# A change to a kernel

A Trainium2 kernel in Tile for eight cores. Each change is traced through the code before it is run; then its result is given, and at the end why.

## The inputs

From the reference program:

~~~python
D_MODEL = 1024
BATCH = 1
SEQ = 1024
DEPTH = 1
CHUNK = 64
EPS = 1e-6
CONV_CH = D_MODEL
CONV_WIDTH = 31
SGU_CH = D_MODEL
SGU_GROUPS = 8
SGU_GROUP_CH = SGU_CH // SGU_GROUPS
SGU_BLOCK = 128
IN_WIDTH = 2 * CONV_CH + 2 * SGU_CH + 2 * D_MODEL
PEER_HEADS = 8
PEER_N_KEYS = 128
PEER_N_EXPERTS = PEER_N_KEYS * PEER_N_KEYS
PEER_TOPK = 16
PEER_D_KEY = 256
PEER_D_HALF = PEER_D_KEY // 2
PEER_TOKEN_BLOCK = 128
kernel_name = "hybrid_conv_sgu_peer_adaln_block"
_drawn_inputs = setup_float32
def setup_float32(seed: int = 0) -> dict:
    key = jax.random.key(0)
    ks = jax.random.split(key, 24)
    f32 = jnp.float32
    L, D = DEPTH, D_MODEL
    def nrm(k, shape, scale):
        return jax.random.normal(k, shape, f32) * scale
    return {
        "x": nrm(ks[0], (BATCH, SEQ, D), 1.0),
        "c": nrm(ks[1], (BATCH, D), 1.0),
        "w_ada": nrm(ks[2], (L, D, 6 * D), 0.5 * D ** -0.5),
        "b_ada": nrm(ks[3], (L, 6 * D), 0.01),
        "g_norm1": 1.0 + nrm(ks[4], (L, D), 0.02),
        "w_in": nrm(ks[5], (L, D, IN_WIDTH), D ** -0.5),
        "conv_dw_w": nrm(ks[6], (L, CONV_WIDTH, CONV_CH), CONV_WIDTH ** -0.5),
        "conv_dw_b": nrm(ks[7], (L, CONV_CH), 0.01),
        "conv_ln_g": 1.0 + nrm(ks[8], (L, CONV_CH), 0.02),
        "conv_ln_b": nrm(ks[9], (L, CONV_CH), 0.01),
        "w_conv_out": nrm(ks[10], (L, CONV_CH, D), CONV_CH ** -0.5),
        "sgu_ln_g": 1.0 + nrm(ks[11], (L, SGU_CH), 0.02),
        "sgu_ln_b": nrm(ks[12], (L, SGU_CH), 0.01),
        "w_spatial": nrm(ks[13], (L, SGU_GROUPS, SGU_BLOCK, SGU_BLOCK), SGU_BLOCK ** -0.5),
        "b_spatial": 1.0 + nrm(ks[14], (L, SGU_GROUPS, SGU_BLOCK), 0.02),
        "w_sgu_out": nrm(ks[15], (L, SGU_CH, D), SGU_CH ** -0.5),
        "w_out": nrm(ks[16], (L, D, D), D ** -0.5),
        "g_norm2": 1.0 + nrm(ks[17], (L, D), 0.02),
        "w_query": nrm(ks[18], (L, D, PEER_HEADS * PEER_D_KEY), D ** -0.5),
        "sub_keys": nrm(ks[19], (L, PEER_HEADS, 2, PEER_N_KEYS, PEER_D_HALF), PEER_D_HALF ** -0.5),
        "expert_u": nrm(ks[20], (L, PEER_N_EXPERTS, D), D ** -0.5),
        "expert_v": nrm(ks[21], (L, PEER_N_EXPERTS, D), 1.0),
        "g_final": 1.0 + nrm(ks[22], (D,), 0.02),
    }
def setup_float32(seed=0):
    import zlib
    import numpy as np
    out = dict(_drawn_inputs(seed))
    spreads = {}
    factors = {'g_norm1': 3.98,
     'conv_dw_b': 64.0,
     'conv_ln_g': 200.0,
     'conv_ln_b': 200.0,
     'sgu_ln_g': 99.017,
     'sgu_ln_b': 200.0,
     'b_spatial': 85.835,
     'g_final': 22.046,
     'g_norm2': 46.895}
    for name, (base, spread) in spreads.items():
        noise = np.random.default_rng([zlib.crc32(name.encode()), seed]).standard_normal(out[name].shape)
        drawn = base * np.exp(spread * noise) if base else spread * noise
        out[name] = jnp.asarray(drawn.astype(out[name].dtype))
    for name, factor in factors.items():
        out[name] = (out[name] * factor).astype(out[name].dtype)
    return out
def setup_inputs():
    return {k: jnp.asarray(v).astype(jnp.bfloat16) for k, v in setup_float32(0).items()}
~~~

## The kernel

This version passes the check below. Parts that the changes do not touch are left out, as marked.

~~~python
from concourse import mybir
import concourse.bass as bass
from concourse.masks import make_identity
from concourse.kernels.custom_comms.mesh import tile_mesh_einops_device
BF = mybir.dt.bfloat16
F32 = mybir.dt.float32
U32 = mybir.dt.uint32
ALU = mybir.AluOpType
ACT = mybir.ActivationFunctionType
AX = mybir.AxisListType
EIGHT = ("core_a", "core_b", "hbm")
GROUPS = [list(range(8))]
EPS = 1e-6
DVE_TAPS = 17
ND = 96
NS = 32
STEPS = 32
PT = 48
GT = 7
GS = 10
SPANS = ((0, 48, 64), (48, 32, 0), (80, 16, 0), (96, 32, 32))
def input_shard_spec():
    return {
        "conv_dw_w": (None, None, EIGHT),
        "conv_dw_b": (None, EIGHT),
    }
def kernel(tc, ins, outs):
    nc = tc.nc
    V, S, T = nc.vector, nc.scalar, nc.tensor
    pid = nc.sync.partition_id()
    def a2a(out, in_, pattern):
        tile_mesh_einops_device(tc, out, in_, rearrange=pattern, replica_groups=GROUPS)
    def gather(out, in_, pattern):
        tile_mesh_einops_device(tc, out, in_, repeat=pattern, replica_groups=GROUPS)
    with tc.sbuf_pool(name="sb", bufs=1) as pool, tc.psum_pool(name="ps", bufs=1) as pp, \
            tc.manual_schedule(engines={mybir.EngineType.PE, mybir.EngineType.SP, mybir.EngineType.DVE, mybir.EngineType.Activation, mybir.EngineType.Pool}):
        def t2(shape, dtype=BF, name="t2"):
            return pool.tile(shape, dtype, name=name, tag="t2k", bufs=8)
        def t4(shape, dtype=F32, name="t4"):
            return pool.tile(shape, dtype, name=name, tag="t4k", bufs=4)
        def mm(shape, dtype=F32, name="mm"):
            return pp.tile(shape, dtype, name=name, tag="mm", bufs=6)
        def sm(shape, dtype=F32, name="sm"):
            return pp.tile(shape, dtype, name=name, tag="sm", bufs=2)
        def keep(shape, dtype, name):
            return pool.tile(shape, dtype, name=name)
        ident = keep([128, 128], BF, "ident")
# ... lines 48 to 58 left out
        nc.gpsimd.memset(mhalf[:], -0.5)
        def rsqrt(out, in_, scale=1.0):
            n, f = out.shape
            V.tensor_scalar(out=out, in0=in_, scalar1=scale, scalar2=EPS, op0=ALU.mult, op1=ALU.add)
            nc.gpsimd.tensor_tensor(out=out, in0=out, in1=mhalf[0:n, 0:f], op=ALU.pow)
# ... lines 64 to 67 left out
        DEP = mybir.DependencyInfo(mybir.DependencyClass.Sync, mybir.DependencyReason.DATA)
        def load(out, in_, after=None):
            d = nc.sync.dma_start(out=out, in_=in_)
            if after is not None:
                tc.add_manual_dep(d.ins, after.ins.name, DEP, reason="keep the exchange's path free")
            if len(issued) >= 4:
                tc.add_manual_dep(d.ins, issued[-4].ins.name, DEP, reason="pace the loads")
            issued.append(d)
        def rows(eng, tile_, dst, ap, n):
            eng.dma_start(out=tile_[dst:dst + n, :], in_=ap.rearrange("o (r c) -> (o r) c", c=128))
        rows(nc.sync, cr, 0, ins["c"][:, :], 8)
        rows(S, br, 0, ins["g_norm1"][:, :], 8)
        xt = pool.tile([128, 8, 1024], BF, name="xt", tag="s16a")
        wada = pool.tile([128, 8, 768], BF, name="wada", tag="wada")
        wav = ins["w_ada"][0].rearrange("(k p) c -> p k c", p=128)
        win = pool.tile([128, 6, 8, 128], BF, name="win", tag="gr0")
        wiv = ins["w_in"][0].rearrange("(k p) (s g c) -> p s k g c", p=128, s=6, g=8)
        def load_x(i, eng_load):
            eng_load(xt[:, i, :], ins["x"][0, i * 128:(i + 1) * 128, :])
        def load_win(s_, eng_load):
            eng_load(win[:, s_], wiv[:, s_, :, bass.ds(pid, 1), :].rearrange("p k o c -> p k (o c)"))
        def plain(o, i):
            nc.sync.dma_start(out=o, in_=i)
# ... lines 91 to 101 left out
        UT = pool.tile([128, 8, 2048], BF, name="UT", tag="s32u")
        sgu = pool.tile([128, 8, 1024], BF, name="sgu", tag="s32q")
# ... lines 104 to 111 left out
        S.activation(out=th[:], in_=cv[:], func=ACT.Tanh, scale=0.5)
        cs = keep([128, 8], F32, "cs")
        V.scalar_tensor_tensor(out=cs[:], in0=th[:], scalar=1.0, in1=cv[:], op0=ALU.add, op1=ALU.mult)
        c2 = keep([128, 8, 2], BF, "c2")
        V.tensor_scalar(out=c2[:, :, 0], in0=cs[:], scalar1=0.5, scalar2=None, op0=ALU.mult)
        V.scalar_tensor_tensor(out=c2[:, :, 1], in0=cs[:], scalar=0.5, in1=c2[:, :, 0], op0=ALU.mult, op1=ALU.subtract)
        ssq = keep([128, 8], F32, "ssq")
        rr = keep([128, 8], F32, "rr")
        def stats(i, act):
            junk = UT[:, i, 0:1024]
            if act:
                S.activation(out=junk, in_=xt[:, i, :], func=ACT.Square, accum_out=ssq[:, i:i + 1])
            else:
                V.scalar_tensor_tensor(out=junk, in0=xt[:, i, :], scalar=1.0, in1=xt[:, i, :],
                                       op0=ALU.mult, op1=ALU.mult, accum_out=ssq[:, i:i + 1])
        def diag(qt):
            cl = slice(2 * qt, 2 * qt + 2)
            nc.gpsimd.tensor_scalar(out=rr[:, cl], in0=ssq[:, cl], scalar1=1.0 / 1024, scalar2=EPS, op0=ALU.mult, op1=ALU.add)
            nc.gpsimd.tensor_tensor(out=rr[:, cl], in0=rr[:, cl], in1=mhalf[:, 0:2], op=ALU.pow)
            for i in (2 * qt, 2 * qt + 1):
                nc.gpsimd.tensor_scalar(out=dr[:, i, :], in0=ident[:], scalar1=rr[:, i:i + 1], scalar2=None, op0=ALU.mult)
        nT = pool.tile([128, 8, 1024], BF, name="nT", tag="s16b")
        def xhat_mm(qt):
            res = []
            for h in range(4):
                ps = mm([128, 2, 256], name="xps")
                for k in (0, 1):
                    for i in range(2):
                        T.matmul(ps[:, k, i * 128:(i + 1) * 128], lhsT=xt[:, 2 * qt + i, (2 * h + k) * 128:(2 * h + k + 1) * 128],
                                 rhs=dr[:, 2 * qt + i, :], start=True, stop=True)
                res.append(ps)
            return res
        def xhat_out(qt, pss):
            for k in (0, 2, 1, 3, 4, 6, 5, 7):
                dst = nT[:, k, qt * 256:(qt + 1) * 256]
                ps = pss[k // 2][:, k % 2, :]
                if k // 2 % 2 == 0:
                    S.activation(out=dst, in_=ps, func=ACT.Identity, scale=sc1[:, k:k + 1], bias=modT[:, k:k + 1])
                else:
                    V.tensor_scalar(out=dst, in0=ps, scalar1=sc1[:, k:k + 1], scalar2=modT[:, k:k + 1],
                                    op0=ALU.mult, op1=ALU.add)
        modT = keep([128, 48], F32, "modT")
        modb = keep([128, 6], F32, "modb")
        def modulation(j0, nj):
            mps = sm([128, nj, 2], name="mps")
            for j in range(nj):
                for k in range(8):
                    T.matmul(mps[:, j, :], lhsT=wada[:, k, (j0 + j) * 128:(j0 + j + 1) * 128], rhs=c2[:, k, :],
                             start=(k == 0), stop=(k == 7))
            return mps
        def modulation_out(mps, j0, nj):
            ml = keep([128, nj], F32, "modl%d" % j0)
            V.tensor_reduce(out=ml[:], in_=mps[:], axis=AX.X, op=ALU.add)
            V.tensor_tensor(out=modb[:, j0:j0 + nj], in0=ml[:], in1=vc[:, 8 + j0:8 + j0 + nj], op=ALU.add)
        def modulation_send(j0, nj):
            gather(modT[:, 8 * j0:8 * (j0 + nj)].rearrange("p (r j) -> p r j", r=8), modb[:, j0:j0 + nj], "R p j -> S p R j")
# ... lines 168 to 202 left out
        uring = pool.tile([128, 6, 1024], BF, name="uring", tag="wada")
        uraw = []
        euv = ins["expert_u"].rearrange("o (r i p) d -> (o r) i p d", r=8, p=128)
        def load_u(n):
            for i in range(len(uraw), min(len(uraw) + n, done_u[0] + 6, 16)):
                u_ = uring[:, i % 6, :]
                load(u_, euv[bass.ds(pid, 1), i].rearrange("o p d -> (o p) d"))
                uraw.append(u_)
        done_u = [0]
        def u_transposes(n, pick=lambda i: True, hold=False):
            held = []
            for i in range(done_u[0], min(done_u[0] + n, 16)):
                load_u(i + 1 - len(uraw) if i >= len(uraw) else 0)
                ps = sm([128, 8, 128], BF, name="ups")
                for k in range(8):
                    T.transpose(ps[:, k, :], uraw[i][:, k * 128:(k + 1) * 128], ident[:])
                held.append((i, ps, pick(i)))
                if not hold:
                    u_out(held)
                    held = []
                done_u[0] += 1
            return held
        def u_out(held):
            for i, ps, act in held:
                if act:
                    S.activation(out=UT[:, :, i * 128:(i + 1) * 128], in_=ps[:], func=ACT.Copy)
                else:
                    V.tensor_copy(UT[:, :, i * 128:(i + 1) * 128], ps[:])
        wcs = pool.tile([128, 2, 8, 1024], BF, name="wcs", tag="s32w")
# ... lines 232 to 234 left out
        V.scalar_tensor_tensor(out=sc1[:], in0=modT[:, 8:16], scalar=1.0, in1=vc[:, 0:8], op0=ALU.add, op1=ALU.mult)
# ... lines 236 to 239 left out
        def pT(s_, hf):
            ps = mm([128, 512], name="pps")
            for k in range(8):
                T.matmul(ps[:], lhsT=win[:, s_, k, :], rhs=nT[:, k, hf * 512:(hf + 1) * 512], start=(k == 0), stop=(k == 7))
            return ps
        def pq(s_, qt):
            ps = mm([128, 256], name="pq")
            for k in range(8):
                T.matmul(ps[:], lhsT=win[:, s_, k, :], rhs=nT[:, k, qt * 256:(qt + 1) * 256], start=(k == 0), stop=(k == 7))
            return ps
        def zgate(qt):
            pg = pq(1, qt)
            return pg
        def ztanh(pg):
            tg = t2([128, 256], F32, name="tg")
            S.activation(out=tg[:], in_=pg[:], func=ACT.Tanh, scale=0.5)
            return tg
        def zval(qt, tg):
            pv = pq(0, qt)
            V.scalar_tensor_tensor(out=zp[:, 30 + qt * 256:30 + (qt + 1) * 256], in0=tg[:], scalar=1.0, in1=pv[:],
                                   op0=ALU.add, op1=ALU.mult)
        acc = t4([128, 1024], F32, name="acc")
        first = 31 - DVE_TAPS
        def dve_taps(pairs):
            for hf, k in pairs:
                ah = acc[:, hf * 512:(hf + 1) * 512]
                src = zp[:, k + hf * 512:k + hf * 512 + 512]
                if k == first:
                    V.tensor_scalar(out=ah, in0=src, scalar1=dwh[:, k:k + 1], scalar2=dwb, op0=ALU.mult, op1=ALU.add)
                else:
                    V.scalar_tensor_tensor(out=ah, in0=src, scalar=dwh[:, k:k + 1], in1=ah, op0=ALU.mult, op1=ALU.add)
# ... lines 271 to 294 left out
        V.tensor_scalar(out=dwh[:], in0=vt[:, 0:31], scalar1=0.5, scalar2=None, op0=ALU.mult)
# ... lines 296 to 327 left out
        S.activation(out=vt[:, 32:64], in_=vps2[:], func=ACT.Copy)
# ... lines 329 to 337 left out
        def conv_mm(hf):
            ps = mm([128, 512], name="cps")
            for k in range(first):
                T.matmul(ps[:], lhsT=dg[:, k, :], rhs=zp[:, k + hf * 512:k + hf * 512 + 512], start=(k == 0), stop=(k == first - 1))
            return ps
        zs = t2([128, 8, 128], name="zs")
        def conv_out(hf, ps):
            V.tensor_tensor(out=zs[:].rearrange("p a b -> p (a b)")[:, hf * 512:(hf + 1) * 512], in0=ps[:],
                            in1=acc[:, hf * 512:(hf + 1) * 512], op=ALU.add)
# ... lines 347 to 356 left out
        V.bn_aggr(out=mv[:], in_=st6[:])
# ... lines 358 to 362 left out
        V.tensor_scalar(out=vh[:], in0=vflat, scalar1=mv[:, 0:1], scalar2=vrs[:], op0=ALU.subtract, op1=ALU.mult)
        V.tensor_tensor(out=vh[:], in0=vh[:], in1=gB, op=ALU.mult)
        vl = t2([128, 1024], name="vl")
        V.tensor_tensor(out=vl[:], in0=vh[:], in1=bB, op=ALU.add)
# ... lines 367 to 370 left out
        S.activation(out=wsT[:], in_=wps[:], func=ACT.Copy)
# ... lines 372 to 375 left out
        S.activation(out=xoT[:], in_=xps[:], func=ACT.Copy)
# ... lines 377 to 379 left out
        V.tensor_scalar(out=g1h[:], in0=modT[:, 16:24], scalar1=0.5, scalar2=None, op0=ALU.mult)
        V.scalar_tensor_tensor(out=sc2[:], in0=modT[:, 32:40], scalar=1.0, in1=gn2, op0=ALU.add, op1=ALU.mult)
        zr = t2([128, 8, 128], name="zr")
        wo = pool.tile([128, 8, 1024], BF, name="wo", tag="s16a")
        wov = ins["w_out"][0].rearrange("(k p) c -> p k c", p=128)
        gs_ = pool.tile([128, 8, 2, 128], BF, name="gs_", tag="t4k", bufs=4)
        for s_ in (4, 5):
            for hf in range(2):
                ps = pT(s_, hf)
                S.activation(out=gs_[:, 4 * hf:4 * hf + 4, s_ - 4, :], in_=ps[:].rearrange("p (a b) -> p a b", a=4),
                             func=ACT.Tanh, scale=0.5)
            if s_ == 4:
                for q in range(8):
                    load(wo[:, q:q + 1], wov[:, q:q + 1])
        gr = pool.tile([128, 8, 2, 128], BF, name="gr", tag="t4k", bufs=4)
        a2a(zr[:], zs[:], "R p S f -> S p R f")
        a2a(gr[:].rearrange("p r s f -> p r (s f)"), gs_[:].rearrange("p r s f -> p r (s f)"), "R p S f -> S p R f")
        identf = keep([128, 128], F32, "identf")
        V.tensor_copy(identf[:], ident[:])
        gt = t2([128, 8, 128], name="gt")
        for q in range(2):
            ps = mm([128, 4, 128], name="mixps")
            for i in range(4):
                g = 4 * q + i
                T.matmul(ps[:, i, :], lhsT=vl[:, g * 128:(g + 1) * 128], rhs=wsT[:, g, :], start=True, stop=True)
            mx = t2([128, 4, 128], name="mx")
            V.tensor_tensor(out=mx[:], in0=ps[:], in1=bsB.rearrange("p (g i) -> p g i", g=8)[:, 4 * q:4 * q + 4, :], op=ALU.add)
            got_gt = V.tensor_tensor(out=gt[:, 4 * q:4 * q + 4, :], in0=mx[:], in1=ur[:, 4 * q:4 * q + 4, :], op=ALU.mult)
        u_transposes(2)
        held = u_transposes(1, hold=True)
        zq = t2([128, 8, 128], name="zq")
        S.activation(out=zq[:, 0:4, :], in_=zr[:, 0:4, :], func=ACT.Square)
        V.tensor_tensor(out=zq[:, 4:8, :], in0=zr[:, 4:8, :], in1=zr[:, 4:8, :], op=ALU.mult)
        u_out(held)
        S.activation(out=warm[:], in_=mhalf[:, 0:1], func=ACT.Silu)
# ... lines 415 to 417 left out
        wq = pool.tile([128, 8, 2048], BF, name="wq", tag="s32q")
# ... lines 419 to 424 left out
        for k in range(8):
            T.matmul(sps[:, 1:2], lhsT=zq[:, k, :], rhs=ones[:, 0:1], start=(k == 0), stop=(k == 7))
        mu = keep([128, 2], F32, "mu")
        V.tensor_copy(mu[:], sps[:])
        var = keep([128, 1], F32, "var")
        V.scalar_tensor_tensor(out=var[:], in0=mu[:, 0:1], scalar=mu[:, 0:1], in1=mu[:, 1:2], op0=ALU.mult, op1=ALU.subtract)
        V.tensor_scalar(out=var[:], in0=var[:], scalar1=0.0, scalar2=None, op0=ALU.min)
        rs = keep([128, 1], F32, "rs")
        rsqrt(rs[:], var[:], -1.0)
        dz = t2([128, 2, 128], F32, name="dz")
        V.tensor_scalar(out=dz[:, 0, :], in0=identf[:], scalar1=mu[:, 0:1], scalar2=rs[:], op0=ALU.mult, op1=ALU.mult)
        S.activation(out=dz[:, 1, :], in_=identf[:], func=ACT.Copy, scale=rs[:])
        mb = t4([128, 8, 128], F32, name="mb")
        def proj(q, w, src):
            ps = mm([128, 4, 128], name="prj")
            for i in range(4):
                for k in range(8):
                    T.matmul(ps[:, i, :], lhsT=w[:, k, (4 * q + i) * 128:(4 * q + i + 1) * 128], rhs=src[:, k, :],
                             start=(k == 0), stop=(k == 7))
            return ps
        pb = [proj(0, wcs[:, 1], gt)]
        bps = mm([128, 2, 128], name="bps")
        T.matmul(bps[:], lhsT=onef[:], rhs=dz[:], start=True, stop=True)
        pb.append(proj(1, wcs[:, 1], gt))
        held = u_transposes(2, lambda i: False, hold=True)
# ... lines 450 to 464 left out
        S.activation(out=warm[:], in_=mhalf[:, 0:1], func=ACT.Gelu_apprx_tanh)
# ... lines 466 to 496 left out
        held = u_transposes(2, hold=True)
# ... lines 498 to 501 left out
        V.tensor_copy(r2s[:], rps[:])
        r2 = keep([128, 1], F32, "r2")
        rsqrt(r2[:], r2s[:])
        u_out(held)
        u_transposes(1)
        dn = t2([128, 128], F32, name="dn")
        V.tensor_scalar(out=dn[:], in0=identf[:], scalar1=r2[:], scalar2=None, op0=ALU.mult)
        nps = mm([128, 128], name="nps")
        T.matmul(nps[:], lhsT=onef[:], rhs=dn[:], start=True, stop=True)
        held = u_transposes(1, hold=True)
        n2f = t4([128, 8, 128], F32, name="n2f")
        n2 = t2([128, 8, 128], name="n2")
        for q in range(4):
            kk = slice(2 * q, 2 * q + 2)
            V.tensor_tensor(out=n2f[:, kk, :], in0=hT[:, kk, :], in1=nps[:].unsqueeze(1).to_broadcast([128, 2, 128]), op=ALU.mult)
            for k in (2 * q, 2 * q + 1):
                if k not in (3, 5, 7):
                    S.activation(out=n2[:, k, :], in_=n2f[:, k, :], func=ACT.Identity, scale=sc2[:, k:k + 1], bias=modT[:, 24 + k:25 + k])
                else:
                    V.tensor_scalar(out=n2[:, k, :], in0=n2f[:, k, :], scalar1=sc2[:, k:k + 1], scalar2=modT[:, 24 + k:25 + k],
                                    op0=ALU.mult, op1=ALU.add)
        u_out(held)
        n2a = pool.tile([128, 8, 8, ND], BF, name="n2a", tag="s16b")
        gather(n2a[:], n2[:, :, 0:ND], "R p k t -> S p R k t")
        n2x = t2([128, 8, 4, NS], name="n2x")
        nc.gpsimd.tensor_copy(n2x[:], n2[:, :, ND:128].unsqueeze(2).to_broadcast([128, 8, 4, NS]))
        key = pool.tile([128, 16, 128], U32, name="key", tag="s16a")
        keyf = key[:].bitcast(F32)
        def scores(q, qT):
            ss = mm([128, 4, 128], name="scps")
            for i in range(4):
                T.matmul(ss[:, i, :], lhsT=qT[:, i, :], rhs=skT[:, 4 * q + i, :], start=True, stop=True)
            V.scalar_tensor_tensor(out=key[:, 4 * q:4 * q + 4, :], in0=ss[:].bitcast(U32), scalar=0xFFFFFF80,
                                   in1=jiota[:].unsqueeze(1).to_broadcast([128, 4, 128]),
                                   op0=ALU.bitwise_and, op1=ALU.bitwise_or)
            cs_ = range(4 * q, 4 * q + 4)
            for c in cs_:
                V.max(out=tv[:, c, 0:8], in_=keyf[:, c, :])
            for c in cs_:
                V.match_replace(out=keyf[:, c, :], in_to_replace=tv[:, c, 0:8], in_values=keyf[:, c, :], imm_value=-3.0e38)
            for c in cs_:
                V.max(out=tv[:, c, 8:16], in_=keyf[:, c, :])
        topk = pool.tile([128, 2400], U32, name="topk", tag="gr0")
        used = [0]
        def carve(a, b, dtype):
            n = a * b
            ap = topk[:, used[0]:used[0] + n]
            used[0] += n
            if dtype != U32:
                ap = ap.bitcast(dtype)
            return ap.rearrange("p (a b) -> p a b", a=a)
# ... lines 553 to 568 left out
        Vt = pool.tile([128, 16, 1024], BF, name="Vt", tag="s32q")
# ... lines 570 to 572 left out
        ga_ = pool.tile([128, 16384], BF, name="ga_", tag="s32w")
        ga = ga_[:, 0:16 * 8 * ND].rearrange("p (i r t) -> p i r t", i=16, r=8)
        def phase_a(st):
            i, th_ = divmod(st, 2)
            ps = mm([128, 4, ND], name="aps")
            for k in range(8):
                T.matmul(ps[:], lhsT=UT[:, k, i * 128:(i + 1) * 128], rhs=n2a[:, 4 * th_:4 * th_ + 4, k, 0:ND],
                         start=(k == 0), stop=(k == 7))
            S.activation(out=ga[:, i, 4 * th_:4 * th_ + 4, :], in_=ps[:], func=ACT.Gelu_apprx_tanh)
        phase_a(0)
        scores(3, pend)
        n2r = t2([128, 8, 128], name="n2r")
        for st in range(1, GT):
            phase_a(st)
            if st in (2, 3):
                ps = mm([128, 4, 128], name="nrp")
                for i in range(4):
                    T.matmul(ps[:, i, :], lhsT=n2x[:, 4 * (st - 2) + i].rearrange("p j t -> p (j t)"), rhs=ident[:], start=True, stop=True)
                S.activation(out=n2r[:, 4 * (st - 2):4 * (st - 2) + 4, :], in_=ps[:], func=ACT.Copy)
        tvu = tv.bitcast(U32)
        ix = carve(16, 16, U32)
        V.tensor_scalar(out=ix, in0=tvu, scalar1=127, scalar2=None, op0=ALU.bitwise_and)
        val = carve(16, 16, U32)
        V.tensor_scalar(out=val, in0=tvu, scalar1=0xFFFFFF80, scalar2=None, op0=ALU.bitwise_and)
        ixh = carve(8, 16, U32)
        ixv = ix.rearrange("p (h two) j -> p h two j", two=2)
        valv = val.bitcast(F32).rearrange("p (h two) j -> p h two j", two=2)
        V.tensor_scalar(out=ixh, in0=ixv[:, :, 0, :], scalar1=7, scalar2=None, op0=ALU.logical_shift_left)
        cand = carve(8, 50, F32)
        ce = carve(8, 50, U32)
        def candidates(out, first_, second, op):
            off = 0
            for a, nb in ((0, 16), (1, 8), (2, 5), (3, 4), (4, 3)):
                V.tensor_tensor(out=out[:, :, off:off + nb], in0=first_[:, :, a:a + 1].to_broadcast([128, 8, nb]),
                                in1=second[:, :, 0:nb], op=op)
                off += nb
            for a in (5, 6, 7):
                V.tensor_tensor(out=out[:, :, off:off + 2], in0=first_[:, :, a:a + 1].to_broadcast([128, 8, 2]),
                                in1=second[:, :, 0:2], op=op)
                off += 2
            V.tensor_tensor(out=out[:, :, off:off + 8], in0=first_[:, :, 8:16],
                            in1=second[:, :, 0:1].to_broadcast([128, 8, 8]), op=op)
# ... lines 615 to 617 left out
        V.tensor_scalar(out=m1[:], in0=cand[:, :, 0], scalar1=1.0, scalar2=None, op0=ALU.add)
        V.tensor_tensor(out=cand, in0=cand, in1=m1[:].unsqueeze(2).to_broadcast([128, 8, 50]), op=ALU.subtract)
        V.scalar_tensor_tensor(out=ce, in0=cand.bitcast(U32), scalar=0xFFFFC000, in1=ce,
                               op0=ALU.bitwise_and, op1=ALU.bitwise_or)
# ... lines 622 to 631 left out
        V.tensor_scalar(out=d2, in0=kvu, scalar1=0xFFFFC000, scalar2=None, op0=ALU.bitwise_and)
        e1 = carve(8, 16, U32)
        V.tensor_scalar(out=e1, in0=kvu, scalar1=0x3F80, scalar2=7, op0=ALU.bitwise_and, op1=ALU.logical_shift_right)
        e2 = carve(8, 16, U32)
        V.tensor_scalar(out=e2, in0=kvu, scalar1=127, scalar2=None, op0=ALU.bitwise_and)
        trio = keep([128, 3, 128], BF, "trio")
        V.tensor_copy(trio[:, 0, :], e1.rearrange("p h j -> p (h j)"))
        V.tensor_copy(trio[:, 1, :], e2.rearrange("p h j -> p (h j)"))
        ex = carve(8, 16, F32)
        S.activation(out=ex, in_=d2.bitcast(F32), func=ACT.Exp, bias=1.0)
        esum = keep([128, 8], F32, "esum")
        V.tensor_reduce(out=esum[:], in_=ex, axis=AX.X, op=ALU.add)
        einv = keep([128, 8], F32, "einv")
        V.reciprocal(einv[:], esum[:])
        V.tensor_tensor(out=trio[:, 2, :].rearrange("p (h j) -> p h j", h=8), in0=ex,
                        in1=einv[:].unsqueeze(2).to_broadcast([128, 8, 16]), op=ALU.mult)
        pick = t2([128, 4, 128], name="pick")
        nc.gpsimd.memset(pick[:], 0.0)
        for j in range(4):
            nc.gpsimd.tensor_copy(pick[:, j, j * NS:(j + 1) * NS], ident[:, ND:128])
        sel = keep([128, NS], BF, "sel")
        nc.gpsimd.tensor_copy(sel[:], ident[:, 0:NS])
        for j in range(1, 4):
            nc.gpsimd.tensor_tensor(out=sel[:], in0=sel[:], in1=ident[:, j * NS:(j + 1) * NS], op=ALU.add)
        iot = t2([128, 128, 8], name="iot")
        nc.gpsimd.iota(iot[:], pattern=[[1, 128], [0, 8]], base=0, channel_multiplier=0, allow_small_or_imprecise_dtypes=True)
        for st in range(GT, GS):
            phase_a(st)
        tps = sm([128, 3, 128], BF, name="tps")
        for i in range(3):
            T.transpose(tps[:, i, :], trio[:, i, :], ident[:])
        triT = keep([128, 3, 128], BF, "triT")
        sxp = mm([128, 3, STEPS], name="sxp")
        for j in range(4):
            T.matmul(sxp[:], lhsT=pick[:, j, :], rhs=trio[:].rearrange("p r (s j) -> p r s j", j=4)[:, :, :, j],
                     start=(j == 0), stop=(j == 3))
        sx = keep([128, 3, STEPS], F32, "sx")
        V.tensor_copy(sx[:], sxp[:])
        sidx = keep([128, STEPS], U32, "sidx")
        V.scalar_tensor_tensor(out=sidx[:], in0=sx[:, 0, :], scalar=128.0, in1=sx[:, 1, :], op0=ALU.mult, op1=ALU.add)
        V.tensor_copy(triT[:], tps[:])
        gt_early = pool.tile([128, 8192], BF, name="gt_early", tag="gr0")
        chunk_span = [p for p in range(3) for _ in range(SPANS[p][1] // 8)]
        def gate_view(ap, p):
            return ap.rearrange("p (r i t) -> p r i t", r=8, i=16)
        Gr = [gate_view(gt_early[:, 0:6144], 0), gate_view(ga_[:, 16 * 8 * ND:], 1), gate_view(gt_early[:, 6144:], 2)]
        Gsend = []
        gv = pool.tile([128, 8, 1024], BF, name="gv", tag="s16a")
        def send_g(p, dst):
            a2a(dst.rearrange("p r i t -> p r (i t)"), Gsend[p].rearrange("p (s i) t -> p s (i t)", s=8), "R p S f -> S p R f")
        def one_hots(ch):
            t0 = ch * 8
            oa = t2([128, 128, 8], name="oa")
            ob = t2([128, 128, 8], name="ob")
            def bc(r):
                return triT[:, r, t0:t0 + 8].unsqueeze(1).to_broadcast([128, 128, 8])
            V.tensor_tensor(out=oa[:], in0=iot[:], in1=bc(0), op=ALU.is_equal)
            V.tensor_tensor(out=ob[:], in0=iot[:], in1=bc(1), op=ALU.is_equal)
            V.tensor_tensor(out=ob[:], in0=ob[:], in1=bc(2), op=ALU.mult)
            return oa, ob
        def gate_chunk(ch, oa, ob):
            p = chunk_span[ch]
            t0, n, _ = SPANS[p]
            c0 = ch - t0 // 8
            if c0 == 0:
                if p == 0:
                    gw = pool.tile([128, 128, n], BF, name="gw", tag="wada")
                    Gsend.append(gw[:])
                else:
                    Gsend.append(gv[:, 4 * p - 4:4 * p - 4 + n // 8, :].rearrange("p a b -> p (a b)").rearrange("p (j t) -> p j t", t=n))
            for q in range(2):
                ps = mm([128, 4, 128], name="gps")
                for t in range(4):
                    T.matmul(ps[:, t, :], lhsT=ob[:, :, q * 4 + t], rhs=oa[:, :, q * 4 + t], start=True, stop=True)
                l0 = c0 * 8 + q * 4
                S.activation(out=Gsend[p][:, :, l0:l0 + 4], in_=ps[:].rearrange("p t j -> p j t"), func=ACT.Copy)
            if c0 == n // 8 - 1:
                send_g(p, Gr[p])
        def gate_mult(p, i):
            t0, n, _ = SPANS[p]
            V.tensor_tensor(out=ga[:, i, :, t0:t0 + n], in0=ga[:, i, :, t0:t0 + n],
                            in1=Gr[p][:, :, i, :], op=ALU.mult)
        def fetch(dst, table, st):
            nc.gpsimd.indirect_dma_start(out=dst, out_offset=None, in_=ins[table][0],
                                         in_offset=bass.IndirectOffsetOnAxis(ap=sidx[:, st:st + 1], axis=0))
        urows, nxt = {}, [0, 0, 0]
# ... lines 718 to 720 left out
        def fetch_u(n):
            for st in range(nxt[0], min(nxt[0] + n, STEPS)):
                if st % 2 == 0:
                    t_ = t4([128, 2, 1024], BF, name="urow")
                    urows[st], urows[st + 1] = t_[:, 0], t_[:, 1]
                fetch(urows[st], "expert_u", st)
                nxt[0] += 1
        hdone = [0]
        def dot(n, by_dve=False):
            for st in range(nxt[1], min(nxt[1] + n, STEPS)):
                r_ = urows.pop(st)
                if by_dve:
                    V.scalar_tensor_tensor(out=r_, in0=r_, scalar=1.0, in1=n2r[:].rearrange("p k c -> p (k c)"),
                                           op0=ALU.mult, op1=ALU.mult, accum_out=dots[:, st:st + 1])
                else:
                    V.tensor_tensor(out=r_, in0=r_, in1=n2r[:].rearrange("p k c -> p (k c)"), op=ALU.mult)
                    S.activation(out=r_, in_=r_, func=ACT.Copy, accum_out=dots[:, st:st + 1])
                nxt[1] += 1
                if st % 2:
                    fetch_u(2)
                if st % 4 == 1:
                    weigh(st // 4)
        def weigh(groups):
            if groups > hdone[0]:
                g = slice(4 * hdone[0], 4 * groups)
                n = g.stop - g.start
                hdone[0] = groups
                S.activation(out=hs[:, g], in_=dots[:, g], func=ACT.Gelu_apprx_tanh)
                V.tensor_tensor(out=hs[:, g], in0=hs[:, g], in1=sx[:, 2, g], op=ALU.mult)
                V.tensor_tensor(out=hsel[:, g, :], in0=sel[:].unsqueeze(1).to_broadcast([128, n, NS]),
                                in1=hs[:, g].unsqueeze(2).to_broadcast([128, n, NS]), op=ALU.mult)
        def vslot(st):
            return vslots[st % 24]
        def fetch_v(n):
            for st in range(nxt[2], min(nxt[2] + n, STEPS)):
                fetch(vslot(st), "expert_v", st)
                nxt[2] += 1
        NCH = ND // 8
        fetch_u(8)
        oh = {}
        for ch in range(2):
            oh[ch] = one_hots(ch)
        vslots = []
        chunk_at = {GS + 2 + ch * 20 // 12: ch for ch in range(NCH)}
        mults = list(range(16))
        for st in range(GS, 32):
            phase_a(st)
            if st in chunk_at:
                ch = chunk_at[st]
                gate_chunk(ch, *oh.pop(ch))
                if ch + 2 < NCH:
                    oh[ch + 2] = one_hots(ch + 2)
                if ch == 5:
                    vbuf2 = pool.tile([128, 6, 1024], BF, name="vbuf2", tag="wada")
                    vslots += [vbuf2[:, i, :] for i in range(6)] + [gv[:, i, :] for i in (6, 7)]
                if ch == 9:
                    vslots += [gv[:, i, :] for i in range(4)]
                if ch == 11:
                    vslots += [gv[:, i, :] for i in (4, 5)]
            if st >= GS + 2 and st % 7:
                dot(1, st % 3 == 0)
            if st > 21:
                fetch_v(1)
            if st > 19:
                while mults and mults[0] <= st // 2 - 2 and len(mults) > 2 * (31 - st):
                    gate_mult(0, mults.pop(0))
        for i in mults:
            gate_mult(0, i)
        post = pool.tile([128, 16384], BF, name="post", tag="s32u")
        vslots += [post[:, 6144 + i * 1024:7168 + i * 1024] for i in range(10)]
        yx = sm([128, 8, NS], name="yx")
        def sparse_v(c):
            if c == 0:
                T.matmul(yx[:], lhsT=zero[:], rhs=Vt[:, 0, 0:8 * NS], start=True, stop=False, skip_group_check=True)
            for st in range(4 * c, 4 * c + 4):
                for k in range(8):
                    T.matmul(yx[:, k, :], lhsT=vslot(st)[:, k * 128:(k + 1) * 128], rhs=hsel[:, st, :],
                             start=False, stop=(st == STEPS - 1), skip_group_check=True)
        fin_state = {}
        fin_all = pool.tile([128, 1024], BF, name="fin_all")
        fa_all = pool.tile([128, 8, 1024], BF, name="fa_all", tag="s16b")
        def ysend(p, k0, nk):
            t0, n, _ = SPANS[p]
            o = t0 * 64 + k0 * 8 * n
            return post[:, o:o + nk * 8 * n].rearrange("p (s k t) -> p s k t", s=8, k=nk)
        def exchange(p, k0, nk):
            n = SPANS[p][1]
            yr = t4([128, 2048], BF, name="yr")[:, 0:8 * nk * n].rearrange("p (r k t) -> p r k t", r=8, k=nk)
            a2a(yr.rearrange("p r k t -> p r (k t)"), ysend(p, k0, nk).rearrange("p s k t -> p s (k t)"), "R p S f -> S p R f")
            return yr
        def residual(p, src, k0, nk):
            t0, n, _ = SPANS[p]
            ks = slice(k0, k0 + nk)
            bc = [128, nk, n]
            if p not in fin_state:
                fin_state[p] = (pool.tile([128, 8, PT], BF, name="hg", bufs=2)[:, :, 0:n], pool.tile([128, 8, PT], BF, name="fq", bufs=2)[:, :, 0:n])
            hg, fq = fin_state[p]
            xs = t2([128, 512], F32, name="xs")[:, 0:nk * n].rearrange("p (k t) -> p k t", k=nk)
            got = None
            if p < 3:
                got = V.tensor_reduce(out=xs, in_=src.rearrange("p r k t -> p k t r"), axis=AX.X, op=ALU.add)
                src = xs
            V.tensor_tensor(out=xs, in0=src, in1=modT[:, 40 + k0:40 + k0 + nk].unsqueeze(2).to_broadcast(bc), op=ALU.mult)
            V.tensor_tensor(out=xs, in0=xs, in1=hT[:, ks, t0:t0 + n], op=ALU.add)
            S.activation(out=fq[:, ks, :], in_=xs, func=ACT.Square)
            V.tensor_tensor(out=hg[:, ks, :], in0=xs, in1=gfin[:, ks].unsqueeze(2).to_broadcast(bc), op=ALU.mult)
            return got
        def norm(p):
# ... lines 829 to 833 left out
            fs = pool.tile([PT, 1], F32, name="fs", bufs=2)[0:n]
            V.tensor_copy(fs, fps[:])
            fr = pool.tile([PT, 1], F32, name="fr", bufs=2)[0:n]
            rsqrt(fr, fs)
            ops_ = sm([n, 8, 128], BF, name="ops_")
            for k in range(8):
                T.transpose(ops_[:, k, :], hg[:, k, :], ident[:])
            fin_state[p] = (ops_, fr)
        def finish(p):
            ops_, fr = fin_state[p]
            t0, n, base = SPANS[p]
            fin, fa = fin_all[base:base + n], fa_all[base:base + n]
            V.tensor_scalar(out=fin[:, 0:640], in0=ops_[:, 0:5, :].rearrange("p k d -> p (k d)"), scalar1=fr, scalar2=None, op0=ALU.mult)
            S.activation(out=fin[:, 640:1024], in_=ops_[:, 5:8, :].rearrange("p k d -> p (k d)"), func=ACT.Copy, scale=fr)
            gather(fa, fin, "R p f -> S p R f")
        def store(p, after=None):
            t0, n, base = SPANS[p]
            d = nc.sync.dma_start(out=outs[0][0].rearrange("(r t) d -> t r d", r=8)[t0:t0 + n], in_=fa_all[base:base + n])
            if after is not None:
                tc.add_manual_dep(d.ins, after.ins.name, DEP, reason="keep the exchange's path free")
        def v_step(p, k, nk):
            t0, n, _ = SPANS[p]
            ps = mm([128, 8, n], name="yps")
            for i in range(16):
                T.matmul(ps[:], lhsT=Vt[:, i, k * 128:(k + 1) * 128], rhs=ga[:, i, :, t0:t0 + n], start=(i == 0), stop=(i == 15))
            S.activation(out=ysend(p, k // nk * nk, nk)[:, :, k % nk, :], in_=ps[:], func=ACT.Copy)
            if p < 2:
                gate_mult(p + 1, 2 * k)
                gate_mult(p + 1, 2 * k + 1)
        for k in range(8):
            v_step(0, k, 4)
            dot(2, k % 2 == 0)
            fetch_v(1 if k < 4 else 2)
            if k in (3, 5, 7):
                sparse_v((k - 3) // 2)
            if k == 4:
                residual(0, exchange(0, 0, 4), 0, 4)
        weigh(STEPS // 4)
        fetch_v(2)
        for k in range(8):
            v_step(1, k, 4)
            if k == 0:
                yr = exchange(0, 4, 4)
            if k in (0, 2, 3, 5, 6):
                sparse_v((0, 2, 3, 5, 6).index(k) + 3)
            fetch_v((2, 2, 2, 2, 2, 2, 2, 2)[k])
            if k == 1:
                residual(0, yr, 4, 4)
            if k == 4:
                norm(0)
                finish(0)
                store(0)
                yr = exchange(1, 0, 4)
        residual(3, yx[:], 0, 8)
        residual(1, yr, 0, 4)
        yr = exchange(1, 4, 4)
        for k in range(8):
# ... lines 891 to 902 left out
        yr = exchange(2, 4, 4)
# ... lines 904 to 909 left out
~~~

## The check

Each version is built for the chip and then run in the instruction-level simulator with its race detector on. The run must end, and the outputs must be finite and agree with the reference within bounds. A version can fail by a data race, a semaphore race, a deadlock, NaN or inf, wrong values, a read of memory that it has not written, or a refusal by the build. The simulator fills memory that was never written with NaN and refuses most reads of bytes that still belong to an earlier tile. Tile gives a tile its slot at its first write; tiles of one tag take their slots in the order in which the code first writes them, while other ready work may be reordered; a deadlock over slots is found when the kernel is built. The race detector takes semaphore waits and drains, with what follows from them, as order. Queue order serves between TensorE's matmuls and transposes, except in the row-tile case below; on another engine it does not order a compute instruction's write after an earlier compute instruction's read, whatever the distance. It also counts as data races, when nothing orders them, two engines on one PSUM bank and 32-partition quadrant, reads included; two matmuls from different row tiles of one tiling mode into one bank and quadrant; and two Pool instructions in which different Q7 cores both read or both write the same 16 partitions, the cores being counted from each operand's start partition. A wait on an engine's compute instruction covers its earlier compute instructions. Most reads of SBUF or PSUM bytes last written under another tensor's name are refused, padding included.

## Change 1, to the kernel above

~~~diff
--- before.py
+++ after.py
@@ -12,13 +12,14 @@
 GROUPS = [list(range(8))]
 EPS = 1e-6
 DVE_TAPS = 17
-ND = 96
-NS = 32
-STEPS = 32
-PT = 48
+ND = 88
+NS = 40
+NJ = 3
+STEPS = 43
+PT = 40
 GT = 7
 GS = 10
-SPANS = ((0, 48, 64), (48, 32, 0), (80, 16, 0), (96, 32, 32))
+SPANS = ((0, 40, 0), (40, 32, 0), (72, 16, 32), (88, 40, 64))
 def input_shard_spec():
     return {
         "conv_dw_w": (None, None, EIGHT),
@@ -394,8 +395,6 @@
         gr = pool.tile([128, 8, 2, 128], BF, name="gr", tag="t4k", bufs=4)
         a2a(zr[:], zs[:], "R p S f -> S p R f")
         a2a(gr[:].rearrange("p r s f -> p r (s f)"), gs_[:].rearrange("p r s f -> p r (s f)"), "R p S f -> S p R f")
-        identf = keep([128, 128], F32, "identf")
-        V.tensor_copy(identf[:], ident[:])
         gt = t2([128, 8, 128], name="gt")
         for q in range(2):
             ps = mm([128, 4, 128], name="mixps")
@@ -432,8 +431,8 @@
         rs = keep([128, 1], F32, "rs")
         rsqrt(rs[:], var[:], -1.0)
         dz = t2([128, 2, 128], F32, name="dz")
-        V.tensor_scalar(out=dz[:, 0, :], in0=identf[:], scalar1=mu[:, 0:1], scalar2=rs[:], op0=ALU.mult, op1=ALU.mult)
-        S.activation(out=dz[:, 1, :], in_=identf[:], func=ACT.Copy, scale=rs[:])
+        V.tensor_scalar(out=dz[:, 0, :], in0=ident[:], scalar1=mu[:, 0:1], scalar2=rs[:], op0=ALU.mult, op1=ALU.mult)
+        S.activation(out=dz[:, 1, :], in_=ident[:], func=ACT.Copy, scale=rs[:])
         mb = t4([128, 8, 128], F32, name="mb")
         def proj(q, w, src):
             ps = mm([128, 4, 128], name="prj")
@@ -505,7 +504,7 @@
         u_out(held)
         u_transposes(1)
         dn = t2([128, 128], F32, name="dn")
-        V.tensor_scalar(out=dn[:], in0=identf[:], scalar1=r2[:], scalar2=None, op0=ALU.mult)
+        V.tensor_scalar(out=dn[:], in0=ident[:], scalar1=r2[:], scalar2=None, op0=ALU.mult)
         nps = mm([128, 128], name="nps")
         T.matmul(nps[:], lhsT=onef[:], rhs=dn[:], start=True, stop=True)
         held = u_transposes(1, hold=True)
@@ -521,10 +520,13 @@
                     V.tensor_scalar(out=n2[:, k, :], in0=n2f[:, k, :], scalar1=sc2[:, k:k + 1], scalar2=modT[:, 24 + k:25 + k],
                                     op0=ALU.mult, op1=ALU.add)
         u_out(held)
-        n2a = pool.tile([128, 8, 8, ND], BF, name="n2a", tag="s16b")
-        gather(n2a[:], n2[:, :, 0:ND], "R p k t -> S p R k t")
-        n2x = t2([128, 8, 4, NS], name="n2x")
-        nc.gpsimd.tensor_copy(n2x[:], n2[:, :, ND:128].unsqueeze(2).to_broadcast([128, 8, 4, NS]))
+        n2a_ = pool.tile([128, 8192], BF, name="n2a_", tag="s16b")
+        n2a = n2a_[:, 0:64 * ND].rearrange("p (r k t) -> p r k t", r=8, k=8)
+        gather(n2a, n2[:, :, 0:ND], "R p k t -> S p R k t")
+        n2x = t2([128, 8, 128], name="n2x")
+        nc.gpsimd.tensor_copy(n2x[:, :, 0:NJ * NS].rearrange("p k (j t) -> p k j t", j=NJ),
+                              n2[:, :, ND:128].unsqueeze(2).to_broadcast([128, 8, NJ, NS]))
+        nc.gpsimd.tensor_copy(n2x[:, :, NJ * NS:128], n2[:, :, ND:ND + 128 - NJ * NS])
         key = pool.tile([128, 16, 128], U32, name="key", tag="s16a")
         keyf = key[:].bitcast(F32)
         def scores(q, qT):
@@ -587,7 +589,7 @@
             if st in (2, 3):
                 ps = mm([128, 4, 128], name="nrp")
                 for i in range(4):
-                    T.matmul(ps[:, i, :], lhsT=n2x[:, 4 * (st - 2) + i].rearrange("p j t -> p (j t)"), rhs=ident[:], start=True, stop=True)
+                    T.matmul(ps[:, i, :], lhsT=n2x[:, 4 * (st - 2) + i, :], rhs=ident[:], start=True, stop=True)
                 S.activation(out=n2r[:, 4 * (st - 2):4 * (st - 2) + 4, :], in_=ps[:], func=ACT.Copy)
         tvu = tv.bitcast(U32)
         ix = carve(16, 16, U32)
@@ -645,13 +647,13 @@
         V.reciprocal(einv[:], esum[:])
         V.tensor_tensor(out=trio[:, 2, :].rearrange("p (h j) -> p h j", h=8), in0=ex,
                         in1=einv[:].unsqueeze(2).to_broadcast([128, 8, 16]), op=ALU.mult)
-        pick = t2([128, 4, 128], name="pick")
+        pick = t2([128, NJ, 128], name="pick")
         nc.gpsimd.memset(pick[:], 0.0)
-        for j in range(4):
+        for j in range(NJ):
             nc.gpsimd.tensor_copy(pick[:, j, j * NS:(j + 1) * NS], ident[:, ND:128])
         sel = keep([128, NS], BF, "sel")
         nc.gpsimd.tensor_copy(sel[:], ident[:, 0:NS])
-        for j in range(1, 4):
+        for j in range(1, NJ):
             nc.gpsimd.tensor_tensor(out=sel[:], in0=sel[:], in1=ident[:, j * NS:(j + 1) * NS], op=ALU.add)
         iot = t2([128, 128, 8], name="iot")
         nc.gpsimd.iota(iot[:], pattern=[[1, 128], [0, 8]], base=0, channel_multiplier=0, allow_small_or_imprecise_dtypes=True)
@@ -662,9 +664,14 @@
             T.transpose(tps[:, i, :], trio[:, i, :], ident[:])
         triT = keep([128, 3, 128], BF, "triT")
         sxp = mm([128, 3, STEPS], name="sxp")
-        for j in range(4):
-            T.matmul(sxp[:], lhsT=pick[:, j, :], rhs=trio[:].rearrange("p r (s j) -> p r s j", j=4)[:, :, :, j],
-                     start=(j == 0), stop=(j == 3))
+        full = 128 // NJ
+        for j in range(NJ):
+            T.matmul(sxp[:, :, 0:full], lhsT=pick[:, j, :],
+                     rhs=trio[:, :, 0:NJ * full].rearrange("p r (s j) -> p r s j", j=NJ)[:, :, :, j],
+                     start=(j == 0), stop=(j == NJ - 1))
+        for j in range(128 - NJ * full):
+            T.matmul(sxp[:, :, full:full + 1], lhsT=pick[:, j, :], rhs=trio[:, :, NJ * full + j:NJ * full + j + 1],
+                     start=(j == 0), stop=(j == 128 - NJ * full - 1))
         sx = keep([128, 3, STEPS], F32, "sx")
         V.tensor_copy(sx[:], sxp[:])
         sidx = keep([128, STEPS], U32, "sidx")
@@ -674,9 +681,12 @@
         chunk_span = [p for p in range(3) for _ in range(SPANS[p][1] // 8)]
         def gate_view(ap, p):
             return ap.rearrange("p (r i t) -> p r i t", r=8, i=16)
-        Gr = [gate_view(gt_early[:, 0:6144], 0), gate_view(ga_[:, 16 * 8 * ND:], 1), gate_view(gt_early[:, 6144:], 2)]
+        gs1, gs2 = 128 * SPANS[0][1], 128 * (SPANS[0][1] + SPANS[2][1])
+        gd1 = 128 * ND + 128 * SPANS[1][1]
+        Gr = [gate_view(gt_early[:, 0:gs1], 0), gate_view(ga_[:, 128 * ND:gd1], 1), gate_view(gt_early[:, gs1:gs2], 2)]
         Gsend = []
         gv = pool.tile([128, 8, 1024], BF, name="gv", tag="s16a")
+        wv = pool.tile([128, 6, 1024], BF, name="wv", tag="wada")
         def send_g(p, dst):
             a2a(dst.rearrange("p r i t -> p r (i t)"), Gsend[p].rearrange("p (s i) t -> p s (i t)", s=8), "R p S f -> S p R f")
         def one_hots(ch):
@@ -695,8 +705,7 @@
             c0 = ch - t0 // 8
             if c0 == 0:
                 if p == 0:
-                    gw = pool.tile([128, 128, n], BF, name="gw", tag="wada")
-                    Gsend.append(gw[:])
+                    Gsend.append(wv[:, 0:n // 8, :].rearrange("p a b -> p (a b)").rearrange("p (j t) -> p j t", t=n))
                 else:
                     Gsend.append(gv[:, 4 * p - 4:4 * p - 4 + n // 8, :].rearrange("p a b -> p (a b)").rearrange("p (j t) -> p j t", t=n))
             for q in range(2):
@@ -742,7 +751,7 @@
                     weigh(st // 4)
         def weigh(groups):
             if groups > hdone[0]:
-                g = slice(4 * hdone[0], 4 * groups)
+                g = slice(4 * hdone[0], min(4 * groups, STEPS))
                 n = g.stop - g.start
                 hdone[0] = groups
                 S.activation(out=hs[:, g], in_=dots[:, g], func=ACT.Gelu_apprx_tanh)
@@ -750,9 +759,9 @@
                 V.tensor_tensor(out=hsel[:, g, :], in0=sel[:].unsqueeze(1).to_broadcast([128, n, NS]),
                                 in1=hs[:, g].unsqueeze(2).to_broadcast([128, n, NS]), op=ALU.mult)
         def vslot(st):
-            return vslots[st % 24]
+            return vslots[st]
         def fetch_v(n):
-            for st in range(nxt[2], min(nxt[2] + n, STEPS)):
+            for st in range(nxt[2], min(nxt[2] + n, len(vslots))):
                 fetch(vslot(st), "expert_v", st)
                 nxt[2] += 1
         NCH = ND // 8
@@ -760,8 +769,10 @@
         oh = {}
         for ch in range(2):
             oh[ch] = one_hots(ch)
-        vslots = []
-        chunk_at = {GS + 2 + ch * 20 // 12: ch for ch in range(NCH)}
+        vslots = [gv[:, 6, :], gv[:, 7, :], wv[:, 5, :], n2a_[:, 64 * ND:64 * ND + 1024], n2a_[:, 64 * ND + 1024:64 * ND + 2048],
+                  gt_early[:, gs2:gs2 + 1024], ga_[:, gd1:gd1 + 1024]]
+        fetch_v(2)
+        chunk_at = {GS + 2 + ch * 20 // NCH: ch for ch in range(NCH)}
         mults = list(range(16))
         for st in range(GS, 32):
             phase_a(st)
@@ -770,16 +781,14 @@
                 gate_chunk(ch, *oh.pop(ch))
                 if ch + 2 < NCH:
                     oh[ch + 2] = one_hots(ch + 2)
-                if ch == 5:
-                    vbuf2 = pool.tile([128, 6, 1024], BF, name="vbuf2", tag="wada")
-                    vslots += [vbuf2[:, i, :] for i in range(6)] + [gv[:, i, :] for i in (6, 7)]
-                if ch == 9:
+                if ch == 4:
+                    vslots += [wv[:, i, :] for i in range(5)]
+                if ch == 8:
                     vslots += [gv[:, i, :] for i in range(4)]
-                if ch == 11:
+                if ch == 10:
                     vslots += [gv[:, i, :] for i in (4, 5)]
-            if st >= GS + 2 and st % 7:
+            if st >= GS + 2:
                 dot(1, st % 3 == 0)
-            if st > 21:
                 fetch_v(1)
             if st > 19:
                 while mults and mults[0] <= st // 2 - 2 and len(mults) > 2 * (31 - st):
@@ -788,11 +797,12 @@
             gate_mult(0, i)
         post = pool.tile([128, 16384], BF, name="post", tag="s32u")
         vslots += [post[:, 6144 + i * 1024:7168 + i * 1024] for i in range(10)]
+        vslots += (vslots[0:3] + vslots[5:])[:STEPS - len(vslots)]
         yx = sm([128, 8, NS], name="yx")
         def sparse_v(c):
             if c == 0:
                 T.matmul(yx[:], lhsT=zero[:], rhs=Vt[:, 0, 0:8 * NS], start=True, stop=False, skip_group_check=True)
-            for st in range(4 * c, 4 * c + 4):
+            for st in range(4 * c, min(4 * c + 4, STEPS)):
                 for k in range(8):
                     T.matmul(yx[:, k, :], lhsT=vslot(st)[:, k * 128:(k + 1) * 128], rhs=hsel[:, st, :],
                              start=False, stop=(st == STEPS - 1), skip_group_check=True)
@@ -863,20 +873,20 @@
         for k in range(8):
             v_step(0, k, 4)
             dot(2, k % 2 == 0)
-            fetch_v(1 if k < 4 else 2)
+            fetch_v(1)
             if k in (3, 5, 7):
                 sparse_v((k - 3) // 2)
             if k == 4:
                 residual(0, exchange(0, 0, 4), 0, 4)
-        weigh(STEPS // 4)
-        fetch_v(2)
         for k in range(8):
             v_step(1, k, 4)
             if k == 0:
                 yr = exchange(0, 4, 4)
-            if k in (0, 2, 3, 5, 6):
-                sparse_v((0, 2, 3, 5, 6).index(k) + 3)
-            fetch_v((2, 2, 2, 2, 2, 2, 2, 2)[k])
+            dot(2, k % 2 == 0)
+            if nxt[1] == STEPS:
+                weigh(-(-STEPS // 4))
+            sparse_v(k + 3)
+            fetch_v(3)
             if k == 1:
                 residual(0, yr, 4, 4)
             if k == 4:
~~~

### Trace

1. Hunks in order.
 - Constants: ND 88, NS 40, NJ 3, STEPS 43, PT 40, new SPANS.
 - `identf` goes; `dz` and `dn` read bf16 `ident`.
 - `n2a_` (tag s16b, 8192 wide) with `n2a` as a view; `n2x` becomes [128,8,128] filled by two Pool copies.
 - `nrp` operands, `pick`, `sel`, `sxp` follow NJ.
 - `gs1`, `gs2`, `gd1`; the `Gr` views; `wv` (tag wada) replaces `gw` and `vbuf2`.
 - `weigh` is clamped; `vslot` indexes a flat list; `fetch_v` is capped by `len(vslots)`; seven early slots; new `chunk_at`.
 - `dot` runs at every `st >= GS + 2`, and also in the second `v_step` loop; the `fetch_v` counts change.

2. View sizes. `n2a` takes 64*88 = 5632 of 8192; its two row slots end at 7680. `gs1` = 5120 and `gs2` = 7168, so the `gt_early` slot ends at 8192. `ga` takes 11264, `Gr[1]` runs to `gd1` = 15360, and the slot ends at 16384. `Gsend[0]` is `wv[:, 0:5]`, 5120 = 128*40. For p=1 it is `gv` 0..3, for p=2 `gv` 4..5. `ysend` ends at 72*64 + 64*16 = 5632, below post's 6144. Nothing overlaps.

3. PSUM shapes. `aps` is 4*88 = 352 floats, `yps` 8*40 = 320, `yx` 320, `sxp` 3*43 = 129: each fits one bank of 512. Does the second `sxp` group's `start=True` spoil the first? As the Trainium skill's PSUM page states, it clears bits over the bank and not data, and the first group has already stopped. Column 42 is disjoint from 0:42, so `sx` reads good values.

4. Sparse rows. `full` = 42, and 126 of the 128 selections go there; the remaining two (j=0,1) go to column 42. Partitions 120..127, and 80..119 in column 42, receive zeros from `pick`: index 0, weight 0. `n2x` columns 120..127 are written by the second Pool copy, so `n2r` holds no NaN there. `sel` rows 120..127 are zero. The values are right.

5. Value slots. `vslots` grows 7, 12 (ch 4, st 19), 16 (ch 8, st 26), 18 (ch 10, st 30), 28 with post, then 15 reused: 0,1,2,5..16, making 43. `fetch_v(2)` gives 2; trips st 12..16 reach 7; 17 and 18 are capped; 19..23 reach 12; 26..29 reach 16; 30 and 31 reach 18. The first `v_step` loop reaches 26, and the second adds 3 a trip, reaching 43 at k=5. Step 28 reuses slot 0, read by `sparse_v(0)` at k=3 of the first loop; step 42 reuses slot 16, read by `sparse_v(4)` at k=1 of the second. Each reader stands earlier in the code than its overwriting fetch. Slots 3 and 4 (in `n2a_`) are not reused, so `fa_all` on tag s16b needs only `sparse_v(1)`, before `finish(0)`.

6. Early first writes. `gv` is first written by `fetch_v(2)` after `key`'s last reader in `scores(3, pend)`; `gt_early` at st=15, after topk's readers; `wv` at st=12, after the last use of `uring`. None of these waits for a later instruction in the printed lines.

7. Weights. `dot` makes 20 rows in the phase loop, and st=17 calls `weigh(4)`. The first `v_step` loop reaches 36, the second 38, 40, 42, 43; `weigh(11)` at k=3 covers 40..42. `sparse_v(10)` at k=7 comes after it. The allocation of `hsel`, `dots` and `hs` is in omitted lines; presumably it follows STEPS and NS.

8. Output partitions. Bases 0, 0, 32, 64 with 40, 32, 16, 40 rows: p=0 now shares `fin_all` and `fa_all` rows with p=1 and p=2. These are named tiles, so Tile's access tracking makes the later writes of `fa_all` wait for `store(0)`, and those of `fin_all` for the gather of `finish(0)`. That order can only cost time. The body of `norm` is partly omitted.

9. Tag t4k, 4 buffers. Each `urow` tile holds two rows, and `fetch_u(8)` takes all four. After each odd `st`, `fetch_u(2)` puts a new pair into the slot just released, so four stay live until the rows run out. The exchange's `yr = t4([128, 2048], ...)` uses the same tag. Is there a slot for it at k=4 of the first `v_step` loop?

10. Counting before the change: 17 dots in the phase loop (st 14, 21 and 28 skipped). `nxt[0]` is 24 on entry and reaches 32 at k=3. At k=4 `dot(2)` does 25 and 26 and fetches nothing. Live: (26,27), (28,29), (30,31). One slot is free, and `yr` takes it.

11. Counting after: 20 dots, `nxt[0]` = 8 + 2*10 = 28 on entry. k=0 does 20,21 and fetches 28,29; k=3 reaches 36; k=4 does 28,29 and fetches 36,37, since STEPS is 43. Live: (30,31), (32,33), (34,35), (36,37), all four. `residual(0, exchange(0, 0, 4), 0, 4)` then follows in the same trip. The oldest pair is released by rows 30 and 31, whose `dot` stands at k=5.

12. The cycle: `residual` for p<3 begins with `V.tensor_reduce` of `yr`, on DVE. `yr` needs the slot of (30,31). That slot is released by `V.tensor_tensor(out=r_, ...)` for rows 30 and 31, also on DVE and later in the code, plus ScalarE's `S.activation(out=r_, ...)`. `tc.manual_schedule` names PE, SP, DVE, Activation and Pool, which reads as each queue keeping the written order. DVE then stands at the reduce for ever. ScalarE's `S.activation(out=fq...)` of the same residual also stands before its dot. If DVE work could move ahead, rows 30 and 31 would free the slot, since both are already fetched; the explicit schedule speaks against it.

13. The second exchange, k=0 of the second loop: live (36,37), (38,39), (40,41), (42). `yr` waits for dots 36 and 37, in the same trip, before `residual(0, yr, 4, 4)` at k=1. That one closes.

14. Removed `identf`: `dz` and `dn` multiply bf16 `ident` into F32 outputs, legal on both engines; ones and zeros are exact. The extra `fetch_v` and `dot` calls bring no new engine or PSUM pairing.

15. Weighing: views, values, slot reuse and PSUM hold. The one fault is t4k: four live `urow` pairs when `yr` is wanted, with their release queued behind `yr`'s reader. It is certain if the written order stands, and the build should find it. The remaining doubt is whether the scheduler may pull the later dots forward. The forecast is a deadlock over slots.

Verdict before the run: it deadlocks (chance of passing: 23 in 100).

### Result

The version deadlocked.

~~~text
concourse.bass_interp.DeadlockException: Deadlock detected!
Tile yr_2632 (needed by I-2634, InstRemoteDMABroadcastHostgenTriggerAnt from custom_comms/mesh.py::135) is waiting for a slot of tag 't4k' of pool 'sb' (bufs=4); all of that tag's slots are held by urow_2485, urow_2517, urow_2554, urow_2619.
If the tiles on a line above must be live at the same time, raise bufs= for their tag or give some of them another tag.
Core 0, ins I-2635, InstRegisterAlu from custom_comms/mesh.py::135 deadlocked waiting for instruction I-2634, InstRemoteDMABroadcastHostgenTriggerAnt from custom_comms/mesh.py::135 to start in instruction I-2635
Core 0, ins I-2637, InstRemoteDMABroadcastHostgenTriggerAnt from custom_comms/mesh.py::144 deadlocked waiting for instruction I-2634, InstRemoteDMABroadcastHostgenTriggerAnt from custom_comms/mesh.py::135 to complete in instruction I-2637
Core 0, ins I-2637, InstRemoteDMABroadcastHostgenTriggerAnt from custom_comms/mesh.py::144 deadlocked waiting for instruction I-2635, InstRegisterAlu from custom_comms/mesh.py::135 to start in instruction I-2637
Core 0, ins I-2638, InstRemoteWaitInc from custom_comms/mesh.py::156 deadlocked waiting for instruction I-2637, InstRemoteDMABroadcastHostgenTriggerAnt from custom_comms/mesh.py::144 to complete in instruction I-2638
Core 0, ins I-2638, InstRemoteWaitInc from custom_comms/mesh.py::156 deadlocked waiting for instruction I-2634, InstRemoteDMABroadcastHostgenTriggerAnt from custom_comms/mesh.py::135 to start in instruction I-2638
Core 0, ins I-2642, InstTensorReduce from kernel.py::831 deadlocked waiting for instruction I-2638, InstRemoteWaitInc from custom_comms/mesh.py::156 to complete in instruction I-2642
Core 0, ins I-2643, InstTensorTensor from kernel.py::833 deadlocked waiting for instruction I-2642, InstTensorReduce from kernel.py::831 to complete in instruction I-2643
[cut]
~~~

## Trying a fix

Steps 11 and 12 found it: the tile `yr_2632` wants tag 't4k' while `urow_2485`, `urow_2517`, `urow_2554` and `urow_2619` fill its four buffers, and I-2642, the reduce, stands before their releasing dots. The refill after row 29 must be skipped; later refills still reach row 42.

~~~diff
--- before.py
+++ after.py
@@ -746,5 +746,5 @@
                     S.activation(out=r_, in_=r_, func=ACT.Copy, accum_out=dots[:, st:st + 1])
                 nxt[1] += 1
-                if st % 2:
+                if st % 2 and st != 29:
                     fetch_u(2)
                 if st % 4 == 1:
~~~

At k=4 three pairs stay live, (30,31), (32,33) and (34,35), so `yr` takes the slot of (28,29). Rows 31, 33, 35 and 37 then fetch 36 to 42, each before its dot, and the second exchange also finds a slot. The remaining risk is a fault that the deadlock hid, in the left-out tail or in the rows of `fin_all` and `fa_all` now shared; the printed counts for value slots and weights close. Chance of passing: 80 in 100.

The patched version passed the check.

The run confirms that skipping one refill frees a slot for `yr`, and the check met no second fault behind it; the patched version was not run on a chip. The patch cures the fault and keeps the change's other hunks. From row 29 on it gives up one pair of rows fetched ahead. "The refill after row 29 must be skipped" is too strong: by the same count, leaving the exchange at k=4 and moving only the residual behind the dots of k=5 should break the cycle too. Moving the exchange as well would not do, because `fetch_u(2)` after row 31 would take the freed slot first.

## Why change 1 failed

When all slots of its tag are held, a tile that needs a slot can be written only after the last use of some tile that holds one. When that use, or an instruction it needs, is queued behind the new tile's own reader or behind an instruction that waits for that reader, neither can proceed. Here the limit comes from `bufs=4`, and the order from DVE and ScalarE keeping their written order under `tc.manual_schedule`.

The passing kernel was protected by `STEPS = 32`: `fetch_u` ran out of rows at k=3, which left three pairs at k=4.

On a chip. The build stops while the instructions are being ordered, so no program exists and nothing reaches a chip.

The trace in hindsight. The forecast was right. Step 11 decided it, counting four live pairs at k=4; step 12 drew the cycle. Recounted, 17 dots and 24 rows fetched before the change, and 20 and 28 after it, agree with the code.

The deadlock settles the doubt left in steps 12 and 15: the later dots were not pulled ahead of the reduce. One sentence of step 12 is false: DVE work moving ahead would not alone free the slot. At k=5 `by_dve` is false, so rows 30 and 31 also need ScalarE's `S.activation(out=r_, ...)`, which stands behind the residual's `fq` activation. Step 12's reading of `tc.manual_schedule` as written order was a guess, borne out for this case.

Step 7 rested on the unprinted allocation of `hsel`, `dots` and `hs`, step 8 partly on the omitted body of `norm`. The deadlock did not test them; the patched version passed with both unchanged. It also keeps step 13's second exchange in its place, but with a slot free there, so the wait that step 13 describes no longer arises.

To carry over. When a step count or prefetch rate grows under a manual schedule, recount the live tiles of each shared tag at every other tile's first write, and check that neither the release which that write needs, nor anything the release depends on, is queued behind that tile's own reader or behind an instruction that waits for that reader.
